# A change to a kernel

A Trainium2 kernel in Tile. Each change is traced through the code before it is run; then its result is given, and at the end why.

## The inputs

From the reference program:

~~~python
D_MODEL = 2048
BATCH = 1
SEQ = 256
DEPTH = 1
N_BRANCH = 4
BRANCH_W = 512
ML_HEADS = 4
ML_DQK = 64
ML_DV = 128
ML_CHUNK = 128
ML_CONV = 3
ATT_WINDOW = (128, 512, 2048)
ATT_DIL = (1, 4, 16)
ATT_NGROUP = 3
ATT_HEADS = 8
ATT_DH = 64
ATT_W = ATT_NGROUP * ATT_HEADS * ATT_DH
SG_CHUNK = 128
SG_GROUPS = 4
SG_DG = BRANCH_W // SG_GROUPS
POOL_WINDOWS = (2, 4, 8, 16)
POOL_DG = BRANCH_W // len(POOL_WINDOWS)
N_EGROUPS = 4
EXP_PER_GROUP = 8
N_EXPERTS = N_EGROUPS * EXP_PER_GROUP
TOP_K = 2
D_EXPERT = 512
MOE_BLOCK = 128
ALPHA = (2.0 * DEPTH) ** 0.25
BETA = (8.0 * DEPTH) ** -0.25
LN_EPS = 1e-5
NEG = -1e30
IN_SIZES = (ML_HEADS * ML_DQK, ML_HEADS * ML_DQK, ML_HEADS * ML_DV, ML_HEADS * ML_DV, 2 * 2 * ML_HEADS,
            ATT_W, ATT_W, ATT_W, BRANCH_W, BRANCH_W, BRANCH_W)
D_IN = sum(IN_SIZES)
IN_SPLITS = tuple(int(c) for c in np.cumsum(IN_SIZES)[:-1])
kernel_name = "hybrid_bidir_mlstm_dilattn_sgmlp_pool_hmoe"
_first_inputs = setup_inputs
~~~

The reference program's inputs, by name, type and shape:

~~~text
x: float32 [1, 256, 2048]
w_in: float32 [1, 2048, 7696]
ml_conv_w: float32 [1, 3, 512]
ml_gate_b: float32 [1, 2, 2, 4]
ml_norm_w: float32 [1, 512]
sg_ln_g: float32 [1, 512]
sg_ln_b: float32 [1, 512]
sg_w: float32 [1, 4, 128, 128]
sg_b: float32 [1, 4, 128]
pool_w: float32 [1, 4, 128, 128]
pool_scale: float32 [1, 512]
w_gate: float32 [1, 2048, 8192]
b_gate: float32 [1, 8192]
w_branch: float32 [1, 4, 512, 2048]
w_out: float32 [1, 2048, 2048]
ln1_g: float32 [1, 2048]
ln1_b: float32 [1, 2048]
w_router_group: float32 [1, 2048, 4]
b_router_group: float32 [1, 4]
w_router_expert: float32 [1, 2048, 32]
b_router_expert: float32 [1, 32]
w_exp_gate: float32 [1, 32, 2048, 512]
w_exp_up: float32 [1, 32, 2048, 512]
w_exp_down: float32 [1, 32, 512, 2048]
ln2_g: float32 [1, 2048]
ln2_b: float32 [1, 2048]
~~~

## The kernel

This version passes the check below. Parts that the changes do not touch are left out, as marked.

~~~python
# ... lines 1 to 4 stand in the diff
from concourse.bass import ds
from concourse.masks import make_identity
from concourse._compat import with_exitstack
F32 = mybir.dt.float32
F32R = mybir.dt.float32r
I32 = mybir.dt.int32
BF = mybir.dt.bfloat16
AF = mybir.ActivationFunctionType
OP = mybir.AluOpType
AX = mybir.AxisListType.X
PSUM = bass.MemoryType.PSUM
P = 128
T = 256
D = 2048
KT = D // P
NB = 4
NE = 32
CAP = 64
DE = 512
ALPHA = 2.0 ** 0.25
EPS = 1e-5
NEG = -1e30
MQ, MV, MO, AQ, AK, AV, SU, SV, PP = 0, 512, 1024, 1552, 3088, 4624, 6160, 6672, 7184
KC = 2
# ... lines 29 to 36 stand in the diff
WARM, START = 5, 40
@with_exitstack
def kernel_body(ctx: ExitStack, tc: tile.TileContext, a, out):
    nc = tc.nc
    V, S, G, PE = nc.vector, nc.scalar, nc.gpsimd, nc.tensor
    def pool(name, bufs=1, **kw):
        return ctx.enter_context(tc.tile_pool(name=name, bufs=bufs, **kw))
    loads_in_order = ExitStack()
    loads_in_order.enter_context(tc.manual_schedule(engines={mybir.EngineType.SP}))
    glob = pool("glob")
    dense = ctx.enter_context(ExitStack())
    pool_x = ExitStack()
    bigx = ExitStack()
    splp = dense.enter_context(tc.tile_pool(name="splp", bufs=SPLN))
    rawp = dense.enter_context(tc.tile_pool(name="rawp", bufs=RAWN))
    bigm = dense.enter_context(tc.tile_pool(name="bigm", bufs=1))
    big = bigx.enter_context(tc.tile_pool(name="big", bufs=1))
# ... lines 54 to 59 left out
    def sm(name):
        return psm.tile([P, 512], F32, tag="sm", name=name)
    def acc2(name):
        return pacc.tile([P, 1024], F32, tag="acc", name=name)
    bg = []
    def tick():
        while bg:
            try:
                next(bg[0])
                return
            except StopIteration:
                bg.pop(0)
    def drain():
        while bg:
            tick()
    zeros = splp.tile([P, P], mybir.dt.bfloat16, tag="lo", name="zeros")
    V.memset(zeros, 0.0)
    pz = sm("pz")
    for i in range(START):
        PE.matmul(pz[:, 0:P], zeros, zeros, start=True, stop=True)
    xh = big_tile("b1", F32R, "xh").rearrange("p (k t) -> p k t", k=KT)
    xl = big_tile("b2", F32R, "xl").rearrange("p (k t) -> p k t", k=KT)
    def split(hi, lo, src):
        S.activation(hi, src, AF.Copy)
        V.tensor_tensor(lo, src, hi.bitcast(F32), op=OP.subtract)
    def load_x(k0, n):
        r = rawp.tile([P, n, T], F32, tag="raw", name="xraw")
        nc.sync.dma_start(r, a["xT"].rearrange("(p k) t -> p k t", p=P)[:, k0:k0 + n])
        split(xh[:, k0:k0 + n], xl[:, k0:k0 + n], r)
    def load_split(view, k0, c0, xload=False):
# ... lines 90 to 93 left out
        n = 1 if xload and k0 == 0 else KC
        for k in range(0, KC, n):
            nc.sync.dma_start(r[:, k:k + n], view[:, k0 + k:k0 + k + n, c0:c0 + w])
            if xload:
                load_x(k0 + k, n)
            split(h[:, k:k + n], l[:, k:k + n], r[:, k:k + n])
        if xload and k0 == KT - 2 * KC:
            started.append(G.tensor_copy(glob.tile([1, 1], F32, name="mark"), r[0:1, 0, 0:1]).ins)
        return h, l
    def weight_blocks():
# ... lines 104 to 106 left out
        for c0 in IN_ORDER:
            for k0 in range(0, KT, KC):
                yield win, k0, c0, c0 == MQ
        for db in range(4):
            for n in MIXERS:
                for k0 in range(0, KT, KC):
                    yield wgv, k0, n * D + 512 * db
                for k0 in range(0, 4, KC):
                    yield a["w_branch"][n].rearrange("(k p) c -> p k c", p=P), k0, 512 * db
        for c in range(4):
            for k0 in range(0, KT, KC):
                yield wov, k0, 512 * c
    blocks = weight_blocks()
    ready, started = [], []
    def side_load(dst, src):
        with tc.issue_after(started[0]):
            nc.gpsimd.dma_start(dst, src)
    def next_block():
        while len(ready) < SPLN - 1:
            spec = next(blocks, None)
            if spec is None:
                break
            ready.append(load_split(*spec))
        return ready.pop(0)
    def dense_T(nk, rh, rl):
        ps = acc2("ps_t")
        for k0 in range(0, nk, KC):
            h, l = next_block()
            for m in range(4):
                o = ps[:, m * T:(m + 1) * T]
                for k in range(KC):
                    kk = k0 + k
                    for i, (wt, x) in enumerate(((h, rh), (h, rl), (l, rh))):
                        PE.matmul(o, wt[:, k, m * P:(m + 1) * P], x[:, kk, :],
                                  start=(kk == 0 and i == 0 and (m % 2 == 0)), stop=(kk == nk - 1 and i == 2),
                                  skip_group_check=True)
            tick()
        return ps
    def dense_N(nk, rh, rl, between=None, halves=False):
        ps = [acc2("ps_n")]
        if halves:
            ps.append(acc2("ps_n"))
        groups = [[k0] for k0 in range(0, nk, KC)]
# ... lines 150 to 152 left out
        for g in groups:
            parts = []
            for k0 in g:
                parts.append(next_block())
                if between is not None:
                    between(k0)
            for th in range(2):
                o = out[th]
                t = slice(th * P, (th + 1) * P)
                for k0, (h, l) in zip(g, parts):
                    for k in range(KC):
                        kk = k0 + k
                        for i, (x, wt) in enumerate(((rh, h), (rh, l), (rl, h))):
                            x = x[kk // 4][:, kk % 4] if isinstance(x, list) else x[:, kk]
                            PE.matmul(o, x[:, t], wt[:, k, :], start=(kk == 0 and i == 0),
                                      stop=(kk == nk - 1 and i == 2))
            for _ in g:
                tick()
        return out if halves else ps[0]
    yh = big_tile("b3", F32R, "yh").rearrange("p (n k t) -> p n k t", n=NB, k=4)
    yl = big_tile("b4", F32R, "yl").rearrange("p (n k t) -> p n k t", n=NB, k=4)
    ident = glob.tile([P, P], F32, name="ident")
    epsc = glob.tile([P, 1], F32, name="epsc")
    cols = glob.tile([P, 116], F32, name="cols")
# ... lines 177 to 180 left out
    wr = glob.tile([P, KT, 36], F32, name="wr")
    wrs = glob.tile([P, 2, 36], F32, name="wrs")
    g1k = glob.tile([P, KT], F32, name="g1k")
    b1k = glob.tile([P, KT], F32, name="b1k")
    rbias = glob.tile([1, 36], F32, name="rbias")
    def constants():
        make_identity(nc, ident)
        V.memset(epsc, EPS)
# ... lines 189 to 227 left out
    mix = mixx.enter_context(tc.tile_pool(name="mix", bufs=1, side="right"))
# ... lines 229 to 251 left out
    def mlstm_gates():
# ... lines 253 to 257 left out
        pg = sm("ps_gates")
# ... lines 259 to 267 left out
    def mlstm():
# ... lines 269 to 282 left out
        S.activation(e, e, AF.Exp, scale=-1.0)
        V.tensor_scalar(w, e, 1.0, None, op0=OP.add)
        yield
        S.activation(y, w, AF.Ln)
        V.tensor_scalar(w, w, 1.0, None, op0=OP.subtract)
        V.tensor_scalar(den, w, 0.0, None, op0=OP.is_equal)
        V.tensor_tensor(w, w, den, op=OP.add)
        yield
        V.tensor_tensor(y, y, den, op=OP.add)
        V.reciprocal(w, w)
        V.tensor_tensor(y, y, w, op=OP.mult)
        V.tensor_tensor(y, y, e, op=OP.mult)
        yield
        lf = den
        V.scalar_tensor_tensor(lf, zf, 0.0, y, op0=OP.min, op1=OP.subtract)
        fl2, zi2 = rt_("fl2"), rt_("zi2")
        for dst, src in ((fl2, lf), (zi2, zi)):
# ... lines 300 to 302 left out
        on = rt_("e")
        G.memset(on, 1.0)
        bc = rt_("w")
        V.tensor_tensor_scan(bc, on, fl2, 0.0, op0=OP.mult, op1=OP.add)
        aa = zi2
        V.tensor_tensor(aa, zi2, bc, op=OP.subtract)
        yield
        mm = rt_("y")
        V.tensor_tensor_scan(mm, aa, aa, 0.0, op0=OP.max, op1=OP.max)
        flr = rt_("fl2")
        V.tensor_tensor(flr, bc, mm, op=OP.add)
        S.activation(flr, flr, AF.Exp, scale=-1.0)
        yield
        arow, nmrow, frow = rt_("zi"), rt_("zf"), rt_("den")
        for dst, src, sc in ((arow, aa, 1.0), (nmrow, mm, -1.0), (frow, flr, 1.0)):
# ... lines 318 to 325 left out
        for dst, src in ((acol, arow), (fcol, frow)):
# ... lines 327 to 331 left out
        stat = mix.tile([P, 8, 6], F32, name="stat")
# ... lines 333 to 357 left out
        def values(h, d):
            r = 32 * d + h
            psn = sm("ps_n")
            for t in range(2):
                src = [s for s in range(2) if (s <= t if d == 0 else s >= t)]
# ... lines 363 to 439 left out
    def pooling():
# ... lines 441 to 443 left out
        for g in range(4):
# ... lines 445 to 451 left out
            src, n = pp[:, g], 272
            w = 1
            while w < 2 * h:
# ... lines 455 to 457 left out
                src, w = nx, 2 * w
# ... lines 459 to 467 left out
            split(yh[:, 3, g], yl[:, 3, g], yt)
    bg.append(constants())
    ps = dense_T(KT, xh, xl)
    V.memset(qkp[:, :, 0:1], 0.0)
    V.memset(qkp[:, :, 257:258], 0.0)
    S.activation(qkp[:, :, 1:257], ps.rearrange("p (m t) -> p m t", m=4), AF.Copy)
    bg.append(conv_silu())
    ps = dense_N(KT, xh, xl)
    V.memset(vaug[:, :, :, 128:129], 1.0)
    S.activation(vaug[:, :, :, 0:128], ps.rearrange("p (s h d) -> p s h d", s=2, h=4), AF.Copy)
    bg.append(mlstm_gates())
    ps = dense_T(KT, xh, xl)
    S.activation(m6[:, 0:1024], ps, AF.Sigmoid)
    bg.append(sg_constants())
    bg.append(mlstm())
    ps = dense_T(KT, xh, xl)
    S.activation(m6[:, 2048:3072], ps, AF.Gelu_apprx_tanh)
    ps = dense_N(KT, xh, xl)
    S.activation(m6b[:, 0:1024], ps, AF.Gelu_apprx_tanh)
    bg.append(spatial_gating())
    side_load(pw, a["pool_w"].rearrange("g c d -> c g d"))
    G.memset(pp, 0.0)
    ps = dense_T(KT, xh, xl)
    S.activation(pp[:, :, 8:264], ps.rearrange("p (m t) -> p m t", m=4), AF.Copy)
    bg.append(pooling())
# ... lines 493 to 495 left out
    def v_rows(g, vT):
        for s in range(2):
            pt = sm("pt_v")
            for m in range(4):
                PE.transpose(pt[:, m * P:(m + 1) * P], vT[:, m, s * P:(s + 1) * P], ident)
            S.activation(va[:, g, s], pt, AF.Copy)
            yield
    for g in range(3):
        ps = dense_T(KT, xh, xl)
        vT = rawp.tile([P, 4, T], F32, tag="raw", name="vT")
        for m in range(4):
            S.activation(vT[:, m].rearrange(perm_o, **pk), ps[:, m * T:(m + 1) * T].rearrange(perm_i, **pk), AF.Copy)
        bg.insert(0, v_rows(g, vT))
    drain()
    mixx.close()
    attx = ExitStack()
    att = attx.enter_context(tc.tile_pool(name="att", bufs=1, side="right", reuse_waits="tile"))
# ... lines 513 to 515 left out
    def distances():
        G.iota(jrow.rearrange(perm_o, **pk), pattern=[[1, 4], [4, 4], [16, 16]], base=0, channel_multiplier=0,
               allow_small_or_imprecise_dtypes=True)
        yield
        pt = sm("pt_j")
# ... lines 521 to 525 left out
        for s in range(2):
            dist = att.tile([P, T], F32, tag="yta", name="dist", bufs=2)
            V.tensor_scalar(dist, jrow, icol[:, s:s + 1], None, op0=OP.subtract)
# ... lines 529 to 532 left out
            dint = att.tile([P, P], I32, tag="dint", name="dint", bufs=2)
            V.tensor_copy(dint, dist[:, s * P:(s + 1) * P])
            for g, msk in ((1, 3), (2, 15)):
                o = nd[:, s, T + P * (g - 1):T + P * g]
                dm = att.tile([P, P], I32, tag="dint", name="dm", bufs=2)
                V.tensor_scalar(dm, dint, msk, None, op0=OP.bitwise_and)
                dmf = att.tile([P, P], F32, tag="sc", name="dmf", bufs=2)
# ... lines 540 to 544 left out
    bg.append(distances())
    bg.append(router_constants())
# ... lines 547 to 549 left out
    G.memset(k2.rearrange("p i g j t -> p (i g j t)").bitcast(F32), 0.0)
    for g in range(3):
        ps = dense_T(KT, xh, xl)
        for m in range(4):
            V.tensor_copy(ka[:, 4 * g + m].rearrange(perm_o, **pk), ps[:, m * T:(m + 1) * T].rearrange(perm_i, **pk))
    for g in range(3):
        ps = dense_T(KT, xh, xl)
        for m in range(4):
            S.activation(qa[:, 4 * g + m].rearrange(perm_o, **pk), ps[:, m * T:(m + 1) * T].rearrange(perm_i, **pk),
                         AF.Copy, scale=0.125)
    def attention():
        sc, pT = {}, {}
        def parts(hp):
            S.activation(q2[0], qa[:, hp:12:4], AF.Copy)
            G.tensor_tensor(q2[1], qa[:, hp:12:4], q2[0].bitcast(F32), op=OP.subtract)
            for j in range(2):
                pr = slice(64 * j, 64 * j + 64)
                S.activation(k2[pr, 0, :, j], ka[pr, hp:12:4], AF.Copy)
                G.tensor_tensor(k2[pr, 1, :, j], ka[pr, hp:12:4], k2[pr, 0, :, j].bitcast(F32), op=OP.subtract)
        def scores(hp, s):
            own = slice(s * P, (s + 1) * P)
            pss = [sm("ps_att") for _ in range(2)]
# ... lines 572 to 579 left out
            for j in range(2):
                slope = 2.0 ** (-(2 * hp + j + 1) / 3.0)
                t = att.tile([P, 512], F32, tag="sc", name="sc", bufs=2)
# ... lines 583 to 586 left out
                st = att.tile([P, 4], F32, tag="st", name="st", bufs=4)
                V.tensor_reduce(st[:, 0:1], t, axis=AX, op=OP.max, negate=True)
                S.activation(t, t, AF.Exp, bias=st[:, 0:1], accum_out=st[:, 1:2])
# ... lines 590 to 592 left out
        def turn(hp, s, j):
            if s == 0:
                pT[hp, j] = att.tile([P, 2, 512], F32, tag="pT", name="pT", bufs=3)
            ptp = sm("pt_p")
            for b in range(4):
                PE.transpose(ptp[:, b * P:(b + 1) * P], sc[hp, s, j][:, b * P:(b + 1) * P], ident)
            S.activation(pT[hp, j][:, s], ptp, AF.Copy)
        def outputs(hp):
            po = sm("ps_o")
            blocks = [(0, 0, None), (0, 1, None)] + [(g, s, s) for g in (1, 2) for s in range(2)]
            for i, (g, kt, s) in enumerate(blocks):
                b = kt if g == 0 else g + 1
                for j in range(2):
                    h = 2 * hp + j
                    pr = slice(64 * j, 64 * j + 64)
                    o = po[pr, :T].rearrange("p (s q) -> p s q", s=2) if s is None else po[pr, s * P:(s + 1) * P]
                    src = pT[hp, j][:, :, b * P:(b + 1) * P] if s is None else pT[hp, j][:, s, b * P:(b + 1) * P]
                    PE.matmul(o, va[:, g, kt, 64 * h:64 * h + 64], src, start=(i == 0), stop=(i >= 4),
                              skip_group_check=True)
            yt = att.tile([P, T], F32, tag="yta", name="yta", bufs=2)
            V.tensor_copy(yt.rearrange(perm_i, **pk), po[:, :T].rearrange(perm_o, **pk))
            split(yh[:, 1, hp], yl[:, 1, hp], yt)
# ... lines 615 to 617 left out
        for i in range(len(units) + 1):
            if i < len(units):
                scores(*units[i])
                yield
                if i % 2 and i < 7:
                    parts(units[i][0] + 1)
            if i:
                for j in range(2):
                    turn(*units[i - 1], j)
                    yield
# ... lines 628 to 634 stand in the diff
    def expert_loads():
        for p in range(NE // 2):
            for wv in (w1v, w3v):
                for k0 in range(0, KT, 2):
                    for j in range(2):
                        yield wv[2 * p + j][:, k0 * DE:(k0 + 2) * DE]
            if p == NE // 2 - 1:
                for c, w in LAST:
                    for k in range(0, 4, 1024 // w):
                        for j in range(2):
                            yield w2v[2 * p + j][:, k:k + 1024 // w, c:c + w]
                continue
            for hf in range(2):
                for k in range(4):
                    for j in range(2):
                        yield w2v[2 * p + j][:, k, hf * 1024:(hf + 1) * 1024]
    loads = list(expert_loads())
    loaded = {}
# ... lines 653 to 677 stand in the diff
        src = loads[i]
        nc.sync.dma_start(t if len(src.shape) == 2 else t.rearrange("p (k c) -> p k c", k=src.shape[1]), src)
        loaded[i] = t
    def eload():
        while used[0] not in loaded:
            prefetch()
        used[0] += 1
        return loaded.pop(used[0] - 1)
    def early():
        for i in range(EARLY[1]):
            if i >= EARLY[0] and (i - EARLY[0]) % EARLY[2] == 0:
                prefetch()
# ... lines 690 to 692 left out
    bg.append(attention())
    gat = att
    for db in range(4):
        mer = gat.tile([P, 4 * T], F32, tag="mer", name="mer")
        for i, n in enumerate(MIXERS):
            ps = dense_T(KT, xh, xl)
            sig = gat.tile([P, 4 * T], F32, tag="sig", name="sig")
            for m in range(4):
                e = n * 16 + db * 4 + m
                S.activation(sig[:, m * T:(m + 1) * T], ps[:, m * T:(m + 1) * T], AF.Sigmoid, bias=bgate[:, e:e + 1])
            if db == 0 and n == 1:
                drain()
            ps = dense_T(4, yh[:, n], yl[:, n])
# ... lines 706 to 714 left out
        if db == 0:
            attx.close()
            pool_x.close()
            rings.append(pool("ring_e", RINGS[0], side="right", reuse_waits="tile"))
            gatx = ExitStack()
            gat = gatx.enter_context(tc.tile_pool(name="gat", bufs=1, side="right", reuse_waits="tile"))
        if db == 2:
            bg.append(early())
    drain()
    gatx.close()
    bigx.close()
    x1p.append(pool("x1p", side="right", reuse_waits="tile"))
    rings.append(pool("ring_a", RINGS[1], side="right", reuse_waits="tile"))
    x1 = x1p[0].tile([P, 2, D], F32, name="x1")
    def bcast_row(dst, src, row):
        nc.gpsimd.dma_start(row, src.rearrange("(o c) -> o c", o=1))
        G.partition_broadcast(dst, row)
    stat = glob.tile([P, 2, 5, 6], F32, name="lstat")
    def ln_stats(s):
        mv = glob.tile([P, 2], F32, tag="lmv", name="lmv", bufs=2)
        rs = glob.tile([P, 2], F32, tag="lrs", name="lrs", bufs=2)
        V.bn_aggr(mv, stat[:, s, 0:4])
        S.activation(rs[:, 0:1], mv[:, 1:2], AF.Sqrt, bias=epsc)
# ... lines 738 to 740 left out
    wrp = ExitStack()
    wrt = wrp.enter_context(tc.tile_pool(name="wrt", bufs=1))
    wr2 = wrt.tile([P, 12, 72], F32R, name="wr2")
    split(wr2[:, :, 0:36], wr2[:, :, 36:72], wr[:, 0:12])
    stack = glob.tile([72, 36], F32, name="stack")
    V.tensor_tensor(stack, ident[0:72, 0:36], ident[0:72, 36:72], op=OP.add)
    pl, pl2 = sm("ps_lg"), sm("ps_lg2")
    last = [None]
    def router_products(c):
        yield
        for j in range(0, 4, 2):
            pt = sm("pt_x1")
            for i in range(2):
                for s in range(2):
                    k = 4 * c + j + i
                    PE.transpose(pt[:, i * T + s * P:i * T + (s + 1) * P], x1[:, s, k * P:(k + 1) * P], ident)
# ... lines 757 to 764 left out
        if c == 2:
            S.activation(glob.tile([P, 1], F32, tag="warm", name="warm"), stat[:, 0, 2, 1:2], AF.Sqrt, bias=epsc, scale=0.0)
            lgt = rawp.tile([72, T], F32, tag="raw", name="lgt")
            S.activation(lgt, pl2[0:72, :T], AF.Copy)
# ... lines 769 to 772 left out
    def last_router_products(s):
        pt = sm("pt_x1")
        for i in range(4):
            PE.transpose(pt[:, i * P:(i + 1) * P], x1[:, s, (12 + i) * P:(13 + i) * P], ident)
        xt = splp.tile([P, 512], F32, tag="lo", name="x1T")
        S.activation(xt, pt, AF.Copy)
        for i in range(4):
            last[0] = PE.matmul(pl[:, 36 * s:36 * s + 36], xt[:, i * P:(i + 1) * P], wr[:, 12 + i],
                                start=False, stop=(i == 3), skip_group_check=True)
    for c in range(4):
        cc = slice(512 * c, 512 * (c + 1))
        nc.gpsimd.dma_start(x1[:, :, cc], a["x"].rearrange("(s p) c -> p s c", p=P)[:, :, cc])
        ps = dense_N(KT, mh, ml, lambda k0: prefetch() if k0 in AHEAD[c] else None, halves=c == 3)
        for s in range(2):
            V.scalar_tensor_tensor(x1[:, s, cc], x1[:, s, cc], ALPHA, ps[s] if c == 3 else ps[:, 512 * s:512 * (s + 1)],
                                   op0=OP.mult, op1=OP.add)
            V.bn_stats(stat[:, s, c], x1[:, s, cc])
            if c == 3:
                last_router_products(s)
        if c < 3:
            bg.append(router_products(c))
# ... lines 794 to 817 stand in the diff
    G.iota(i64, pattern=[[1, CAP]], base=1, channel_multiplier=0, allow_small_or_imprecise_dtypes=True)
    onesb = rt.tile([P, P], BF, name="onesb")
    G.memset(onesb, 1.0)
    upper = rt.tile([P, P], BF, name="upper")
    G.affine_select(upper, onesb, pattern=[[1, P]], compare_op=OP.is_gt, fill=0.0, base=0, channel_multiplier=-1)
    r1 = lambda n: rt.tile([P, 2, 1], F32, name=n)
    def first_max(src, n, nm):
        mx, ix = r1("mx" + nm), r1("ix" + nm)
        eq = rt.tile([P, 2, n], F32, name="eq" + nm)
        V.tensor_reduce(mx, src, axis=AX, op=OP.max)
        for s in range(2):
            V.scalar_tensor_tensor(eq[:, s], src[:, s], mx[:, s], iv[:, :n], op0=OP.is_equal, op1=OP.mult)
        V.tensor_reduce(ix, eq, axis=AX, op=OP.min)
# ... lines 831 to 836 left out
    V.tensor_tensor(le.rearrange("p s (g e) -> p s g e", g=4), lg[:, :, 4:36].rearrange("p s (g e) -> p s g e", g=4),
                    gneg[:, :, :, None].to_broadcast([P, 2, 4, 8]), op=OP.add)
# ... lines 839 to 849 left out
    junk = sm("junk")
    with tc.issue_after(last[0].ins):
        for i in range(WARM):
            PE.matmul(junk, wrf[:, 0:P], wrf[:, 0:512], start=True, stop=True)
    pp_ = sm("ps_pos")
# ... lines 855 to 862 left out
    def route_weights():
        pe4 = rt.tile([P, 2, 4], F32, name="pe4")
        V.tensor_tensor(pe4, lg[:, :, 0:4], gmx.to_broadcast([P, 2, 4]), op=OP.subtract)
        S.activation(pe4, pe4, AF.Exp)
        psel = r1("psel")
        V.tensor_reduce(psel, pe4, axis=AX, op=OP.add)
        V.reciprocal(psel, psel)
        ex, w1s, w2s = r1("ex"), r1("w1s"), r1("w2s")
        V.tensor_tensor(ex, mx2, mx1, op=OP.subtract)
        S.activation(ex, ex, AF.Exp)
        V.tensor_scalar(w1s, ex, 1.0, None, op0=OP.add)
        V.reciprocal(w1s, w1s)
        V.tensor_tensor(w2s, ex, w1s, op=OP.mult)
        V.tensor_tensor(w1s, w1s, psel, op=OP.mult)
        V.tensor_tensor(w2s, w2s, psel, op=OP.mult)
        for s in range(2):
            V.tensor_scalar(wts[:, s], iv, ix2[:, s], w2s[:, s], op0=OP.is_equal, op1=OP.mult)
            V.scalar_tensor_tensor(wts[:, s], oh1[:, s], w1s[:, s], wts[:, s], op0=OP.mult, op1=OP.add)
        pc = sm("ps_cnt")
        for s in range(2):
            PE.matmul(pc[:, 0:NE], onesb, asg[:, s], start=(s == 0), stop=(s == 1))
        V.tensor_copy(cnt[:, 0:NE], pc[0:1, 0:NE])
        V.tensor_reduce(cnt[:, NE:NE + 1], pc[0:1, 0:NE], axis=AX, op=OP.max)
    lnrow = wrf[0:16, 0:512]
    for j, k in enumerate(("ln1_g", "ln1_b", "ln2_g", "ln2_b")):
        nc.gpsimd.dma_start(lnrow[4 * j:4 * j + 4], a[k].rearrange("(m c) -> m c", c=512))
    def ln_row(r):
# ... lines 890 to 901 stand in the diff
            for j in range(2):
                pg = ln_row(4 * j + c)
# ... lines 904 to 912 stand in the diff
    def affine(i, o, src, k):
        if i % 2:
            return S.activation(o, src, AF.Identity, bias=b1k[:, k:k + 1], scale=g1k[:, k:k + 1])
        return V.tensor_scalar(o, src, g1k[:, k:k + 1], b1k[:, k:k + 1], op0=OP.mult, op1=OP.add)
    def late_block(e, b):
        pcol = ex_p[0].tile([P, 2, 2], F32, tag="pcol", name="pcol")
        V.tensor_scalar(pcol[:, 0, :, None], pos[:, :, ds(e, 1)], float(b * CAP), None, op0=OP.subtract)
        V.tensor_copy(pcol[:, 1, :, None], wts[:, :, ds(e, 1)])
        oh = ex_p[0].tile([P, 2, CAP], F32, tag="oh", name="oh_l", bufs=2)
        ow = ex_p[0].tile([P, 2, CAP], F32, tag="ow", name="ow_l")
# ... lines 923 to 940 stand in the diff
                              start=(k0 + k == 0), stop=(k0 + k == KT - 1))
        hst = ex_p[0].tile([P, 2, DE], F32, tag="hs", name="hs_l")
        hs = hst[:, 0]
        S.activation(hs[:CAP], gu[:CAP, 0:512], AF.Silu)
        V.tensor_tensor(hs[:CAP], hs[:CAP], gu[:CAP, 512:1024], op=OP.mult)
        hsk = hs[:CAP].rearrange("p (f k) -> p k f", k=4)
        pt = sm("pt_l")
        for k in range(4):
            PE.transpose(pt[:, k * CAP:(k + 1) * CAP], hsk[:, k], ident[:CAP, :CAP])
        hT = hst[:, 1, :4 * CAP].rearrange("p (k c) -> p k c", k=4)
        V.tensor_copy(hT.rearrange("p k c -> p (k c)"), pt[:, :4 * CAP])
        pt = sm("pt_l2")
        for s in range(2):
            PE.transpose(pt[:CAP, s * P:(s + 1) * P], ow[:, s], ident)
        cb = ex_p[0].tile([P, 2 * P], F32, tag="cb", name="cb_l")
        V.tensor_copy(cb[:CAP], pt[:CAP, :2 * P])
# ... lines 957 to 968 stand in the diff
                    pc = sm("ps_cl")
# ... lines 970 to 1023 stand in the diff
            PE.transpose(pt[:, s * P:(s + 1) * P], ohf[s], ident)
        for s in range(2):
            PE.matmul(pt[:, 2 * P:2 * P + 2], ohf[s], wts[:, s, 2 * p:2 * p + 2], start=(s == 0), stop=(s == 1),
                      skip_group_check=True)
        cb = ex_p[0].tile([P, 2 * P], F32R, tag="cb", name="cb")
        V.tensor_copy(cb, pt[:, :2 * P])
# ... lines 1030 to 1104 stand in the diff
    def ln2_stats():
        for s in range(2):
            V.bn_aggr(lmv[:, s], stat[:, s])
        S.activation(lrs, lmv[:, :, 1], AF.Sqrt, bias=epsc)
        V.reciprocal(lrs, lrs)
        V.scalar_tensor_tensor(lnb, lmv[:, :, 0], -1.0, lrs, op0=OP.mult, op1=OP.mult)
    ln2_stats()
    loads_in_order.close()
    with tc.If(most > CAP):
        with tc.For_i(0, NE) as e:
            n = nc.values_load(cnt[0:1, ds(e, 1)], min_val=0, max_val=T)
            for b in range(1, T // CAP):
                with tc.If(n > b * CAP):
                    late_block(e, b)
        for s in range(2):
            for i, (c, w) in enumerate(LAST):
                V.bn_stats(stat[:, s, i], acc[:, s, c:c + w])
        ln2_stats()
    ctx.enter_context(tc.manual_schedule(engines={mybir.EngineType.DVE, mybir.EngineType.Pool, mybir.EngineType.SP}))
# ... lines 1124 to 1137 stand in the diff
         "b_router_expert", "w_exp_gate", "w_exp_up", "w_exp_down", "ln2_g", "ln2_b"]
def _layout(inputs):
    import numpy as _np
    arr = {n: _np.asarray(inputs[n])[0] for n in _SAME}
    arr["sg_b"] = arr["sg_b"].reshape(-1)
    x = _np.asarray(inputs["x"])[0]
    arr["x"] = x
    arr["xT"] = x.T
    arr["sg_wT"] = _np.asarray(inputs["sg_w"])[0].transpose(2, 0, 1)
    return {n: _np.ascontiguousarray(v) for n, v in arr.items()}
def kernel(**inputs):
    import numpy as _np
    import concourse.bacc as _bacc
    import concourse.tile as _tile
    from concourse import mybir as _mybir
    from concourse.bass_utils import run_bass_kernel_spmd as _run
# ... lines 1154 to 1158 left out
    out = nc.dram_tensor("out_0_dram", (T, D), F32, kind="ExternalOutput").ap()
# ... lines 1160 to 1162 left out
    return r.results[0]["out_0_dram"].reshape(1, T, D)
~~~

## The check

Each version is built for the chip and then run in the instruction-level simulator with its race detector on. The run must end, and the outputs must be finite and agree with the reference within bounds. A version can fail by a data race, a semaphore race, a deadlock, NaN or inf, wrong values, a read of memory that it has not written, or a refusal by the build. The simulator fills memory that was never written with NaN and refuses most reads of bytes that still belong to an earlier tile. Tile gives a tile its slot at its first write; tiles of one tag take their slots in the order in which the code first writes them, while other ready work may be reordered; a deadlock over slots is found when the kernel is built.

## Change 1, to the kernel above

~~~diff
--- before.py
+++ after.py
@@ -1,4 +1,5 @@
-from contextlib import ExitStack, nullcontext
+from contextlib import ExitStack
+from itertools import count
 import concourse.bass as bass
 import concourse.tile as tile
 from concourse import mybir
@@ -29,8 +30,8 @@
 RAWN, SPLN = 6, 3
 IN_ORDER = [MQ, MV, MO, SU, SV, PP] + [c + 512 * g for c in (AV, AK, AQ) for g in range(3)]
 MIXERS = 0, 2, 3, 1
-RINGS, LATE = (10, 12, 6, 1, 1, 1, 1, 1, 1), 8
-TURN = (0, 10), (1, 12), (2, 1), (6, 1), (7, 1), (2, 5), (3, 1), (4, 1), (5, 1), (8, 1)
+RINGS, LATE = (10, 16, 6, 1, 1, 1, 1), 8
+TURN = (0, 10), (1, 16), (2, 1), (4, 1), (5, 1), (2, 5), (3, 1), (6, 1)
 LAST = (0, 512), (512, 512), (1024, 512), (1536, 256), (1792, 256)
 EARLY = 24, 40, 2
 AHEAD = (0, 4, 8, 12, 14), (0, 4, 8, 12, 14), (0, 4, 8, 12), (0, 4, 8, 12)
@@ -628,7 +629,7 @@
                 if i % 2 == 0:
                     outputs(units[i - 1][0])
                     yield
-    rings, x1p, xs_p, ex_p = [], [], [], []
+    rings, x1p, xk_p, ys_p, xe_p, ex_p = [], [], [], [], [], []
     w1v = a["w_exp_gate"].rearrange("e (p k) f -> e p (k f)", p=P)
     w3v = a["w_exp_up"].rearrange("e (p k) f -> e p (k f)", p=P)
     w2v = a["w_exp_down"].rearrange("e (p k) c -> e p k c", p=P)
@@ -653,25 +654,18 @@
     used = [0]
     def places():
         turn = [i for i in TURN for i in [i[0]] * i[1]]
-        ne = sum(RINGS[:2])
-        slot = lambda i: rings[i].tile([P, 1024], F32, tag="er", name="er")
-        borrowed = 29, 30, 31, 38, 39
-        index = (i for i in range(len(loads)) if i not in borrowed)
-        for i in turn[:ne]:
-            yield next(index), slot(i)
-        acc_ = x1p[0].tile([P, 4, 1024], F32, tag="xa", name="er_acc")
-        for i in range(4):
-            yield next(index), acc_[:, i]
-        for i in turn[ne:]:
-            yield next(index), slot(i)
-        yield 29, ex_p[0].tile([P, 1024], F32, tag="hs", name="er_hs")
-        xe_ = xs_p[0].tile([P, 2, 1024], F32, tag="xe", name="er_xe")
-        yield from zip((30, 31), (xe_[:, i] for i in range(2)))
+        borrowed = 31, 38, 39
+        index = (i for i in count() if i not in borrowed)
+        for i in turn:
+            n = next(index)
+            if n == 32:
+                yield 31, ex_p[0].tile([P, 1024], F32, tag="hs", name="er_hs")
+            yield n, rings[i].tile([P, 1024], F32, tag="er", name="er")
         for i in (38, 39):
-            yield i, xs_p[0].tile([P, 1024], F32, tag="ys", name="er_ys")
+            yield i, ys_p[0].tile([P, 1024], F32, tag="ys", name="er_ys")
         while True:
             for i in turn:
-                yield next(index), slot(i)
+                yield next(index), rings[i].tile([P, 1024], F32, tag="er", name="er")
     place = places()
     def prefetch():
         i, t = next(place)
@@ -794,24 +788,32 @@
     wrp.close()
     mvs, rss = zip(*(ln_stats(s) for s in range(2)))
     dense.close()
-    xs_p.append(pool("xs", 2, reuse_waits="tile"))
+    xk_p.append(pool("xkp", reuse_waits="tile"))
+    ys_p.append(pool("ysp", 2, reuse_waits="tile"))
     rings.append(pool("ring_b", RINGS[2], reuse_waits="tile"))
+    xe_p.append(pool("xep", reuse_waits="tile"))
     for i, n in enumerate(RINGS[3:]):
         rings.append(pool(f"ring_c{i}", n, reuse_waits="tile"))
     rt = pool("rt", 1, reuse_waits="tile")
     ex_p.append(pool("ex", 1, reuse_waits="tile"))
-    x1k = x1.rearrange("p s (q k) -> p s k q", k=KT)
     lg = rt.tile([P, 2, 36], F32, name="lg")
     for s in range(2):
         V.scalar_tensor_tensor(lg[:, s], wrs[:, 0], mvs[s][:, 0:1], pl[:, s * 36:(s + 1) * 36], op0=OP.mult, op1=OP.add)
         V.scalar_tensor_tensor(lg[:, s], lg[:, s], rss[s][:, 0:1], wrs[:, 1], op0=OP.mult, op1=OP.add)
+    xk = xk_p[0].tile([P, 2, KT, P], F32, name="xk")
     for s in range(2):
         for c in range(4):
+            o = xk[:, s, :, 32 * c:32 * (c + 1)]
+            i = x1[:, s, 512 * c:512 * (c + 1)].rearrange("p (q k) -> p k q", k=KT)
+            if c < 3:
+                S.activation(o, i, AF.Identity, bias=rss[s][:, 1:2], scale=rss[s][:, 0:1])
+            else:
+                G.tensor_scalar(o, i, rss[s][:, 0:1], rss[s][:, 1:2], op0=OP.mult, op1=OP.add)
+    for c in range(4):
+        for s in range(2):
             o = x1[:, s, 512 * c:512 * (c + 1)]
-            if c < 3:
-                S.activation(o, o, AF.Identity, bias=rss[s][:, 1:2], scale=rss[s][:, 0:1])
-            else:
-                G.tensor_scalar(o, o, rss[s][:, 0:1], rss[s][:, 1:2], op0=OP.mult, op1=OP.add)
+            G.tensor_scalar(o, o, rss[s][:, 0:1], rss[s][:, 1:2], op0=OP.mult, op1=OP.add)
+    acc = x1
     iv = rt.tile([P, NE], F32, name="iv")
     G.iota(iv, pattern=[[1, NE]], base=-64, channel_multiplier=0, allow_small_or_imprecise_dtypes=True)
     i64 = rt.tile([P, CAP], F32, name="i64")
@@ -890,12 +892,19 @@
         pg = sm("ps_ln")
         PE.matmul(pg, ident[:16, r:r + 1].to_broadcast([16, P]), lnrow, start=True, stop=True)
         return pg
-    gb2 = []
+    gb2 = [], []
+    b2 = a["ln2_b"].rearrange("(o c) -> o c", o=1)
     def ln2_scale():
-        gb2.append(xs_p[0].tile([P, D], F32, tag="xe", name="g2"))
-        for c in range(4):
-            S.activation(gb2[0][:, 512 * c:512 * (c + 1)], ln_row(8 + c), AF.Copy)
-            yield
+        while len(loads) - 1 not in loaded:
+            prefetch()
+        for b in gb2:
+            b += [next(place)[1] for hf in range(2)]
+        for hf in range(2):
+            nc.sync.dma_start(gb2[1][hf], b2[:, 1024 * hf:1024 * (hf + 1)].to_broadcast([P, 1024]))
+        for hf in range(2):
+            for c in range(2):
+                S.activation(gb2[0][hf][:, 512 * c:512 * (c + 1)], ln_row(8 + 2 * hf + c), AF.Copy)
+                yield
     def residual():
         for c in range(4):
             cc = slice(512 * c, 512 * (c + 1))
@@ -904,9 +913,7 @@
                 for s in range(2):
                     o = acc[:, s, cc]
                     if j == 0:
-                        t = xs_p[0].tile([P, 512], F32, tag="ys", name="res")
-                        V.scalar_tensor_tensor(t, x1[:, s, cc], ALPHA, pg, op0=OP.mult, op1=OP.mult)
-                        V.tensor_tensor(o, o, t, op=OP.add)
+                        V.scalar_tensor_tensor(o, o, ALPHA, pg, op0=OP.mult, op1=OP.mult)
                     else:
                         V.scalar_tensor_tensor(o, pg, ALPHA, o, op0=OP.mult, op1=OP.add)
                 yield
@@ -923,18 +930,18 @@
         for s in range(2):
             V.tensor_scalar(oh[:, s], i64, pcol[:, 0, s:s + 1], None, op0=OP.is_equal)
             V.tensor_scalar(ow[:, s], oh[:, s], pcol[:, 1, s:s + 1], None, op0=OP.mult)
-        xe = rings[0].tile([P, KT, CAP], F32, tag="er", name="xe_l")
+        xe = rings[2].tile([P, KT, CAP], F32, tag="er", name="xe_l")
         for k in range(0, KT, 8):
             pd = sm("ps_dl")
             for j in range(8):
                 for s in range(2):
-                    PE.matmul(pd[:, j * CAP:(j + 1) * CAP], x1k[:, s, k + j], oh[:, s], start=(s == 0), stop=(s == 1))
+                    PE.matmul(pd[:, j * CAP:(j + 1) * CAP], xk[:, s, k + j], oh[:, s], start=(s == 0), stop=(s == 1))
             for j in range(8):
                 affine(k // 8, xe[:, k + j], pd[:, j * CAP:(j + 1) * CAP], k + j)
         gu = acc2("gu_l")
         for wv, o0 in ((w1v, 0), (w3v, 512)):
             for k0 in range(0, KT, 2):
-                wt = rings[0].tile([P, 1024], F32, tag="er", name="er_l")
+                wt = rings[2].tile([P, 1024], F32, tag="er", name="er_l")
                 nc.sync.dma_start(wt, wv[ds(e, 1), :, k0 * DE:(k0 + 2) * DE].rearrange("e p f -> (e p) f"))
                 for k in range(2):
                     PE.matmul(gu[:CAP, o0:o0 + 512], xe[:, k0 + k], wt[:, k * DE:(k + 1) * DE],
@@ -957,12 +964,12 @@
         for hf in range(2):
             py = acc2("py_l")
             for k in range(4):
-                wt = rings[0].tile([P, 1024], F32, tag="er", name="er_l")
+                wt = rings[2].tile([P, 1024], F32, tag="er", name="er_l")
                 nc.sync.dma_start(wt, w2v[ds(e, 1), :, k, hf * 1024:(hf + 1) * 1024].rearrange("e p c -> (e p) c"))
                 for c in range(2):
                     PE.matmul(py[:CAP, c * 512:(c + 1) * 512], hT[:, k], wt[:, c * 512:(c + 1) * 512],
                               start=(k == 0), stop=(k == 3))
-            ys = rings[0].tile([P, 1024], F32, tag="er", name="ys_l")
+            ys = rings[2].tile([P, 1024], F32, tag="er", name="ys_l")
             V.tensor_copy(ys[:CAP], py[:CAP])
             for s in range(2):
                 for c in range(2):
@@ -970,54 +977,49 @@
                     PE.matmul(pc, cb[:CAP, s * P:(s + 1) * P], ys[:CAP, c * 512:(c + 1) * 512], start=True, stop=True)
                     o = acc[:, s, hf * 1024 + c * 512:hf * 1024 + (c + 1) * 512]
                     V.tensor_tensor(o, o, pc, op=OP.add)
-    def dispatch(p, keep):
+    def dispatch(p):
         oh = ex_p[0].tile([P, 2, 2, CAP], F32, tag="oh", name="oh", bufs=2)
         eg = slice(2 * p, 2 * p + 2)
         V.tensor_tensor(oh, i64[:, None, None, :].to_broadcast([P, 2, 2, CAP]),
                         pos[:, :, eg, None].to_broadcast([P, 2, 2, CAP]), op=OP.is_equal)
-        xe = xs_p[0].tile([P, KT, 2, CAP], F32, tag="xe", name="xe", bufs=2)
-        keep[p] = xe, oh
-        for k in range(0, KT, 4):
-            pd = sm("ps_d")
-            for j in range(4):
-                for s in range(2):
-                    with tc.issue_after(keep["used"]) if p == 0 and k > 4 else nullcontext():
-                        PE.matmul(pd[:, j * P:(j + 1) * P], x1k[:, s, k + j], oh[:, s].rearrange("p e c -> p (e c)"),
-                                  start=(s == 0), stop=(s == 1))
-            for j in range(4):
-                keep["done", k // 4 % 2] = affine(k // 4, xe[:, k + j].rearrange("p e c -> p (e c)"), pd[:, j * P:(j + 1) * P], k + j)
-            yield
-    def gate_up(p, keep):
+        xe = xe_p[0].tile([P, KT, 2, CAP], F32, tag="xe", name="xe")
+        return xe, oh
+    def dispatch_part(p, k):
+        xe, oh = keep[p]
+        pd = sm("ps_d")
+        for j in range(4):
+            for s in range(2):
+                PE.matmul(pd[:, j * P:(j + 1) * P], xk[:, s, k + j], oh[:, s].rearrange("p e c -> p (e c)"),
+                          start=(s == 0), stop=(s == 1))
+        for j in range(4):
+            affine(k // 4, xe[:, k + j].rearrange("p e c -> p (e c)"), pd[:, j * P:(j + 1) * P], k + j)
+    def gate_up(p, beside):
         gu = acc2("gu")
         for i, o0 in enumerate((0, 512)):
             for k0 in range(0, KT, 2):
-                if (i == 1) == (p > 0) and k0 % 4 == 0:
-                    tick()
-                if 0 < p < 5 and i == 0 and k0 in (4, 10):
-                    next(res, None)
-                if p == NP - 1 and i == 0 and k0 % 4 == 0:
-                    next(scale2)
+                for f in beside.get(8 * i + k0 // 2, ()):
+                    f()
                 xe = keep[p][0]
                 wt = [eload() for j in range(2)]
                 for k in range(2):
                     for j in range(2):
-                        mm = PE.matmul(gu[64 * j:64 * j + 64, o0:o0 + 512], xe[:, k0 + k, j],
-                                       wt[j][:, k * DE:(k + 1) * DE], start=(k0 + k == 0), stop=(k0 + k == KT - 1))
-                keep["used"] = mm.ins
+                        PE.matmul(gu[64 * j:64 * j + 64, o0:o0 + 512], xe[:, k0 + k, j],
+                                  wt[j][:, k * DE:(k + 1) * DE], start=(k0 + k == 0), stop=(k0 + k == KT - 1))
         hst = ex_p[0].tile([P, 2, DE], F32, tag="hs", name="hs")
         hs = hst[:, 0]
         S.activation(hs, gu[:, 0:512], AF.Silu)
         V.tensor_tensor(hs, hs, gu[:, 512:1024], op=OP.mult)
         return hst
-    def down(p, hst, oh, last):
-        hs, hT = hst[:, 0], hst[:, 1].rearrange("p (k c) -> p k c", k=4)
-        if p == 0:
-            tick()
-        hsk = hs.rearrange("p (f k) -> p k f", k=4)
+    def turn_hidden(hst):
+        hT = hst[:, 1].rearrange("p (k c) -> p k c", k=4)
+        hsk = hst[:, 0].rearrange("p (f k) -> p k f", k=4)
         pt = sm("pt_hs")
         for k in range(4):
             PE.transpose(pt[:, k * P:(k + 1) * P], hsk[:, k], ident)
         S.activation(hT.rearrange("p k c -> p (k c)"), pt, AF.Copy)
+        return hT
+    def turn_places(p):
+        oh = keep[p][1]
         pt = sm("pt_oh")
         ohf = [oh[:, s].rearrange("p e c -> p (e c)") for s in range(2)]
         for s in range(2):
@@ -1030,75 +1032,93 @@
         ws = ex_p[0].tile([P, 1], F32, tag="ws", name="ws", bufs=2)
         for j in range(2):
             V.tensor_copy(ws[64 * j:64 * j + 64], pt[64 * j:64 * j + 64, 2 * P + j:2 * P + j + 1])
-        def weighed(src, w=512):
-            t = xs_p[0].tile([P, 2, 512], F32R, tag="ys", name="ys")
-            yh, yl = t[:, 0, 0:w], t[:, 1, 0:w]
-            S.activation(yh, src, AF.Copy, scale=ws)
-            V.scalar_tensor_tensor(yl, src, ws, yh.bitcast(F32), op0=OP.mult, op1=OP.subtract)
-            return yh, yl
-        def combine(c, ys, w=512):
-            pcs = []
-            for s in range(2):
-                pcs.append(sm("ps_c")[:, 0:w])
-                for i in range(2):
-                    PE.matmul(pcs[s], cb[:, s * P:(s + 1) * P], ys[i], start=(i == 0), stop=(i == 1))
-            for s in range(2):
-                o = acc[:, s, c:c + w]
-                if p:
-                    V.tensor_tensor(o, o, pcs[s], op=OP.add)
-                else:
-                    V.tensor_copy(o, pcs[s])
-                if last:
-                    V.bn_stats(stat[:, s, LAST.index((c, w))], o)
-        if last:
-            for c, w in LAST:
-                py = acc2("py")
-                n = 1024 // w
-                for k in range(0, 4, n):
-                    wt = [eload() for j in range(2)]
-                    for i in range(n):
-                        for j in range(2):
-                            PE.matmul(py[64 * j:64 * j + 64, 0:w], hT[:, k + i, 64 * j:64 * j + 64],
-                                      wt[j][:, i * w:(i + 1) * w], start=(k + i == 0), stop=(k + i == 3))
-                combine(c, weighed(py[:, 0:w], w), w)
-            return
-        for hf in range(2):
+        return cb, ws
+    def weighed(src, ws, w=512):
+        t = ys_p[0].tile([P, 2, 512], F32R, tag="ys", name="ys")
+        yh, yl = t[:, 0, 0:w], t[:, 1, 0:w]
+        S.activation(yh, src, AF.Copy, scale=ws)
+        V.scalar_tensor_tensor(yl, src, ws, yh.bitcast(F32), op0=OP.mult, op1=OP.subtract)
+        return yh, yl
+    def combine(c, ys, cb, w=512, last=False):
+        pcs = []
+        for s in range(2):
+            pcs.append(sm("ps_c")[:, 0:w])
+            for i in range(2):
+                PE.matmul(pcs[s], cb[:, s * P:(s + 1) * P], ys[i], start=(i == 0), stop=(i == 1))
+        for s in range(2):
+            o = acc[:, s, c:c + w]
+            V.tensor_tensor(o, o, pcs[s], op=OP.add)
+            if last:
+                V.bn_stats(stat[:, s, LAST.index((c, w))], o)
+    def down_half(hT, ws, hf):
+        py = acc2("py")
+        for k in range(4):
+            wt = [eload() for j in range(2)]
+            for c in range(2):
+                for j in range(2):
+                    PE.matmul(py[64 * j:64 * j + 64, c * 512:(c + 1) * 512], hT[:, k, 64 * j:64 * j + 64],
+                              wt[j][:, c * 512:(c + 1) * 512], start=(k == 0), stop=(k == 3))
+        return [(1024 * hf + 512 * c, weighed(py[:, c * 512:(c + 1) * 512], ws)) for c in range(2)]
+    def down_last(hT, cb, ws):
+        before = None
+        for c, w in LAST:
             py = acc2("py")
-            for k in range(4):
-                if p == 0 and hf == 1 and k < 3:
-                    tick()
+            n = 1024 // w
+            for k in range(0, 4, n):
                 wt = [eload() for j in range(2)]
-                for c in range(2):
+                for i in range(n):
                     for j in range(2):
-                        PE.matmul(py[64 * j:64 * j + 64, c * 512:(c + 1) * 512], hT[:, k, 64 * j:64 * j + 64],
-                                  wt[j][:, c * 512:(c + 1) * 512], start=(k == 0), stop=(k == 3))
-            for c in range(2):
-                combine(1024 * hf + 512 * c, weighed(py[:, c * 512:(c + 1) * 512]))
+                        PE.matmul(py[64 * j:64 * j + 64, 0:w], hT[:, k + i, 64 * j:64 * j + 64],
+                                  wt[j][:, i * w:(i + 1) * w], start=(k + i == 0), stop=(k + i == 3))
+            if before is not None:
+                combine(*before, last=True)
+            before = c, weighed(py[:, 0:w], ws, w), cb, w
+        combine(*before, last=True)
     NP = NE // 2
     keep = {}
-    res, scale2 = residual(), ln2_scale()
-    bg.append(dispatch(0, keep))
-    tick()
+    products_in_order = ExitStack()
+    products_in_order.enter_context(tc.manual_schedule(engines={mybir.EngineType.PE}))
+    keep[0] = dispatch(0)
+    for k in range(0, KT, 4):
+        dispatch_part(0, k)
+    pending = []
+    def finish():
+        while pending:
+            combine(*pending.pop(0))
     for p in range(NP):
         if p == LATE:
             most = nc.values_load(cnt[0:1, NE:NE + 1], min_val=0, max_val=T)
-        if p and p + 1 < NP:
-            bg.append(dispatch(p + 1, keep))
-        hs = gate_up(p, keep)
-        drain()
+        last = p == NP - 1
+        beside = {2: [finish]}
+        if p == 0:
+            res = residual()
+            beside |= {i: [lambda: next(res)] for i in range(4, 12)}
+            beside[3] = [route_weights]
+        if last:
+            scale2 = ln2_scale()
+            beside |= {i: [lambda: next(scale2)] for i in (8, 10, 12, 14)}
+        hst = gate_up(p, beside)
         if p == 0:
             while 39 not in loaded:
                 prefetch()
-            acc = x1p[0].tile([P, 2, D], F32, tag="xa", name="acc")
-            bg.append(dispatch(1, keep))
-            with tc.issue_after(keep["done", 0].ins), tc.issue_after(keep["done", 1].ins):
-                route_weights()
-        if p == NP - 1:
-            S.activation(glob.tile([P, 1], F32, tag="warm", name="warm2"), hs[:, 0, 0:1], AF.Sqrt, bias=epsc, scale=0.0)
-        down(p, hs, keep[p][1], p == NP - 1)
-        drain()
-    gb2.append(xs_p[0].tile([P, D], F32, tag="xe", name="b2"))
-    nc.sync.dma_start(gb2[1], a["ln2_b"].rearrange("(o c) -> o c", o=1).to_broadcast([P, D]))
+        if last:
+            S.activation(glob.tile([P, 1], F32, tag="warm", name="warm2"), hst[:, 0, 0:1], AF.Sqrt, bias=epsc, scale=0.0)
+            hT = turn_hidden(hst)
+            cb, ws = turn_places(p)
+            down_last(hT, cb, ws)
+            break
+        keep[p + 1] = dispatch(p + 1)
+        dispatch_part(p + 1, 0)
+        dispatch_part(p + 1, 4)
+        hT = turn_hidden(hst)
+        cb, ws = turn_places(p)
+        dispatch_part(p + 1, 8)
+        ys = down_half(hT, ws, 0)
+        dispatch_part(p + 1, 12)
+        for c, y in ys:
+            combine(c, y, cb)
+        pending += [(c, y, cb) for c, y in down_half(hT, ws, 1)]
+    products_in_order.close()
     lmv = ex_p[0].tile([P, 2, 2], F32, name="lmv")
     lrs = ex_p[0].tile([P, 2], F32, name="lrs")
     lnb = ex_p[0].tile([P, 2], F32, name="lnb")
@@ -1124,14 +1144,15 @@
     for i, pooled in ((0, 0), (1, 1), (2, 0), (5, 1), (3, 0), (4, 0), (7, 0), (6, 0)):
         s, c = divmod(i, 4)
         cc = slice(512 * c, 512 * (c + 1))
+        g2, bb2 = (t[c // 2][:, 512 * (c % 2):512 * (c % 2) + 512] for t in gb2)
         o = acc[:, s, cc]
         if pooled:
             S.activation(o, o, AF.Identity, bias=lnb[:, s:s + 1], scale=lrs[:, s:s + 1])
-            G.tensor_tensor(o, o, gb2[0][:, cc], op=OP.mult)
-            G.tensor_tensor(o, o, gb2[1][:, cc], op=OP.add)
+            G.tensor_tensor(o, o, g2, op=OP.mult)
+            G.tensor_tensor(o, o, bb2, op=OP.add)
         else:
-            V.scalar_tensor_tensor(o, o, lmv[:, s, 0:1], gb2[0][:, cc], op0=OP.subtract, op1=OP.mult)
-            V.scalar_tensor_tensor(o, o, lrs[:, s:s + 1], gb2[1][:, cc], op0=OP.mult, op1=OP.add)
+            V.scalar_tensor_tensor(o, o, lmv[:, s, 0:1], g2, op0=OP.subtract, op1=OP.mult)
+            V.scalar_tensor_tensor(o, o, lrs[:, s:s + 1], bb2, op0=OP.mult, op1=OP.add)
         nc.sync.dma_start(out[s * P:(s + 1) * P, cc], o)
 _SAME = ["w_in", "ml_conv_w", "ml_gate_b", "ml_norm_w", "sg_ln_g", "sg_ln_b", "sg_b", "pool_w", "pool_scale", "w_gate",
          "b_gate", "w_branch", "w_out", "ln1_g", "ln1_b", "w_router_group", "b_router_group", "w_router_expert",
~~~

### Trace

1. The diff, hunk by hunk.
 - Imports: `nullcontext` goes, `count` comes.
 - `RINGS`, `TURN`: ring_a grows from 12 to 16 slots and ring_c shrinks from six pools to four.
 - `places()`: the borrowed loads are now 31 (tag `hs`), 38 and 39 (tag `ys`). The `xa` and `xe` loans are gone and the index is endless.
 - Pools: `xs` becomes `xkp`, `ysp` and `xep`. A permuted copy `xk` of normalized x1 is made, x1 is then normalized in place, and `acc = x1`.
 - `ln2_scale`: the gain and bias rows take four ring tiles. `residual` works in place.
 - `late_block`: `rings[0]` becomes `rings[2]`, and `x1k` becomes `xk`.
 - Expert functions are split up. PE goes under `manual_schedule`; the second half's combines wait in `pending`; `beside` places side work inside `gate_up`.
 - Output: g2 and bb2 are sliced from two 1024-wide tiles each.

2. Space, per partition. On the right, x1 (16 KiB) + xa (16) + ring_a (48) = 80 KiB before; x1 (16) + ring_a (64) = 80 after. On the left, xs (2×8 + 2×4 = 24) + ring_b (24) + six ring_c (24) = 72 before. After: xk 2·16·128·4 = 16, ysp 8, ring_b 24, xep 16·2·64·4 = 8, ring_c 16, again 72. There is no growth.

3. Early loads. `early` prefetches for i = 24, 26, ..., 38, which is 8. `AHEAD` gives 5+5+4+4 = 18. The sum 26 equals 10+16, so loads 0 to 25 touch only rings 0 and 1, and both exist by then. `TURN` sums to 10+16+1+1+1+5+1+1 = 36, with each ring appearing as often as it has slots; its indices reach 6, and seven pools are appended.

4. Index order. Ring position m = 0..30 holds loads 0..30. At n == 32 load 31 is yielded first into `hs`, then m = 31..35 hold 32..36. Loads 38 and 39 go to `ys`, m = 36 holds 37, and from m = 37 the load is m+3. Does the out-of-order 37 lock anything? Its slot is that of load 0, which PE reads at the first trip of `gate_up(0)`. SP issues 38 and 39 into fresh `ys` slots beforehand. Load 31 is read in the last trip of `gate_up(0)`, before `S.activation(hs, gu[:, 0:512], AF.Silu)` takes the `hs` slot. Loads 38 and 39 are read at k = 3 of the first `down_half`, before `weighed` needs `ys`. All three loans end in time.

5. Copy `xk`. The old view is `x1k[s,k,q] = x1[s, 16q+k]`. The new input for chunk c is [P,16,32] with column 512c+16q'+k = 16(32c+q')+k, and the output is `xk[:, s, :, 32c:32c+32]`, also [P,16,32]. The permutations agree. ScalarE and GpSimd touch only SBUF here, which is legal. The in-place writes follow the raw reads in the code, so Tile orders that write after read. The logits `lg` read `pl` and statistics, not x1.

6. Does acc hold the residual before the first sum? `residual` has 4×2 = 8 yields, and positions 4..11 of `gate_up(0)` call `next(res)` eight times. Each chunk gets o·ALPHA·g, then + ALPHA·b, the same value as the old separate path. The first `combine` is after `gate_up(0)`, since `finish` at position 2 of p = 0 finds `pending` empty. So `V.tensor_tensor(o, o, pcs[s], op=OP.add)` always adds onto a finished residual.

7. `route_weights` now runs at position 3 of `gate_up(0)`. It writes `wts` and `cnt`. The first reader of `wts` is `turn_places(0)`, and `cnt` is loaded at p = 8. Both come later.

8. PE in written order: can it block on its own later work? In a middle trip, p = 7: `gate_up(7)` reads xe(7). `dispatch_part(8, 0)` then writes the single `xe` slot through `affine`, after all reads of xe(7) in PE order. `oh` has two buffers: oh(8) reuses that of 6, while `turn_places(7)` reads oh(7). `down_half(.,0)` fills both `ys` buffers, and two combines empty them before `down_half(.,1)` fills them again. Those stay pending until position 2 of `gate_up(8)`, ahead of the next `weighed`. `cb(7)` is last read there, and `cb(8)` is written only in `turn_places(8)`. `hst(7)` is last read in the second `down_half`, and hst(8) is written after `gate_up(8)`. Written order is itself feasible for every shown tag, so no cycle forms.

9. PSUM. `gu` and each `py` are released by their DVE and ACT readers before a later one needs the slot. `dispatch_part` opens a group per 128-column block only after the previous block's s = 1 matmul. A start clears bits, not data, as the Trainium skill's PSUM page states, so finished blocks survive. The halves j = 0 and 1 of `gu` lie in different quadrants.

10. Last pair. Loads number 16·48 = 768. `LAST` gives 3·4 + 2·2 = 16, the same as an ordinary pair. p = 15 begins at load 720, and position 8 is reached with 736 loads consumed. `ln2_scale` then issues everything through 767 (m = 764) and takes m = 765..768 for gb2. Each slot's previous tenant is at m−36: m = 729..732, loads 732..735. These were read by positions 6 and 7, just before. Could one slot too many be held? Loads 736..767 plus four gb2 tiles make exactly 36, one full turn, so every ring fits. `index` is now `count()`, so 768 and beyond do not end the generator.

11. Does `late_block` meet gb2? m = 765 is turn place 9, ring 0; 766..768 are places 10..12, ring 1. `late_block` uses `rings[2]`, six slots: one for xe, the rest for weights and `ys`. All of ring 2's loads were consumed by then. No gb2 byte is overwritten, and five free slots let the stream advance.

12. gb2 contents. `b += [...]` extends each list in place. The bias halves are written by two SP broadcasts; the gain halves by four activations, at positions 8, 10, 12 and 14, matching four yields. The final slices use c // 2 and c % 2 with width 512, consistent with 1024-wide halves.

13. `down_last`: `before` is (c, ys, cb, w), matching `combine(c, ys, cb, w, last)`. At most one pair of weighed values waits, and the final `combine(*before, last=True)` closes chunk five. `bn_stats` thus covers all of `LAST`. Pending from p = 14 is finished at position 2 of p = 15, before any of these.

14. Names. `last` is rebound from a list to a bool in the loop. Its list uses, `last_router_products` and `tc.issue_after(last[0].ins)`, run earlier, and `combine` has its own parameter. The removed `keep["used"]` and `keep["done"]` have no remaining printed reader; neither has `nullcontext`. Whether a left-out line uses it is not shown.

15. Weighing. The riskiest new access is gb2 taking ring slots while the last 32 loads are outstanding. It closes on the exact count 32 + 4 = 36, with `for b in gb2` run only after position 7. Next is deferred `combine`, closed by `beside = {2: [finish]}`. No fault was found, so the forecast is a pass; the remaining doubt lies in left-out lines and the PE ordering.

Verdict before the run: it passes the check (chance of passing: 86 in 100).

### Result

The version passed the check. It also gave the right result on a Trainium2 chip.

## Why change 1 passed

A near version deadlocked:

~~~text
DeadlockException: Deadlock detected!
Tile xe_l_15748 (needed by I-15711, BassTileConditionalBlock from kernel.py::1130) is waiting for a slot of tag 'er' of pool 'ring_e' (bufs=10); only 4 of that tag's slots are held (by b2_15698, b2_15700, g2_15456, g2_15495), but this control-flow block can't start until as many are free as its body uses.
If the tiles on a line above must be live at the same time, raise bufs= for their tag or give some of them another tag.
  line 1178, in kernel: with _tile.TileContext(nc, schedule_with_timeline_sim=True) as tc:
~~~

From that version to this one (the hunks that bear on the fault; 2 others are left out):

~~~diff
--- before.py
+++ after.py
@@ -655,5 +656,5 @@
         turn = [i for i in TURN for i in [i[0]] * i[1]]
         borrowed = 31, 38, 39
-        index = (i for i in range(len(loads)) if i not in borrowed)
+        index = (i for i in count() if i not in borrowed)
         for i in turn:
             n = next(index)
@@ -892,8 +893,14 @@
         PE.matmul(pg, ident[:16, r:r + 1].to_broadcast([16, P]), lnrow, start=True, stop=True)
         return pg
-    gb2 = [[], []]
+    gb2 = [], []
+    b2 = a["ln2_b"].rearrange("(o c) -> o c", o=1)
     def ln2_scale():
+        while len(loads) - 1 not in loaded:
+            prefetch()
+        for b in gb2:
+            b += [next(place)[1] for hf in range(2)]
         for hf in range(2):
-            gb2[0].append(rings[0].tile([P, 1024], F32, tag="er", name="g2"))
+            nc.sync.dma_start(gb2[1][hf], b2[:, 1024 * hf:1024 * (hf + 1)].to_broadcast([P, 1024]))
+        for hf in range(2):
             for c in range(2):
                 S.activation(gb2[0][hf][:, 512 * c:512 * (c + 1)], ln_row(8 + 2 * hf + c), AF.Copy)
@@ -924,5 +931,5 @@
             V.tensor_scalar(oh[:, s], i64, pcol[:, 0, s:s + 1], None, op0=OP.is_equal)
             V.tensor_scalar(ow[:, s], oh[:, s], pcol[:, 1, s:s + 1], None, op0=OP.mult)
-        xe = rings[0].tile([P, KT, CAP], F32, tag="er", name="xe_l")
+        xe = rings[2].tile([P, KT, CAP], F32, tag="er", name="xe_l")
         for k in range(0, KT, 8):
             pd = sm("ps_dl")
@@ -935,5 +942,5 @@
         for wv, o0 in ((w1v, 0), (w3v, 512)):
             for k0 in range(0, KT, 2):
-                wt = rings[0].tile([P, 1024], F32, tag="er", name="er_l")
+                wt = rings[2].tile([P, 1024], F32, tag="er", name="er_l")
                 nc.sync.dma_start(wt, wv[ds(e, 1), :, k0 * DE:(k0 + 2) * DE].rearrange("e p f -> (e p) f"))
                 for k in range(2):
@@ -958,10 +965,10 @@
             py = acc2("py_l")
             for k in range(4):
-                wt = rings[0].tile([P, 1024], F32, tag="er", name="er_l")
+                wt = rings[2].tile([P, 1024], F32, tag="er", name="er_l")
                 nc.sync.dma_start(wt, w2v[ds(e, 1), :, k, hf * 1024:(hf + 1) * 1024].rearrange("e p c -> (e p) c"))
                 for c in range(2):
                     PE.matmul(py[:CAP, c * 512:(c + 1) * 512], hT[:, k], wt[:, c * 512:(c + 1) * 512],
                               start=(k == 0), stop=(k == 3))
-            ys = rings[0].tile([P, 1024], F32, tag="er", name="ys_l")
+            ys = rings[2].tile([P, 1024], F32, tag="er", name="ys_l")
             V.tensor_copy(ys[:CAP], py[:CAP])
             for s in range(2):
@@ -1113,8 +1120,4 @@
         pending += [(c, y, cb) for c, y in down_half(hT, ws, 1)]
     products_in_order.close()
-    b2 = a["ln2_b"].rearrange("(o c) -> o c", o=1)
-    for hf in range(2):
-        gb2[1].append(rings[0].tile([P, 1024], F32, tag="er", name="b2"))
-        nc.sync.dma_start(gb2[1][hf], b2[:, 1024 * hf:1024 * (hf + 1)].to_broadcast([P, 1024]))
     lmv = ex_p[0].tile([P, 2, 2], F32, name="lmv")
     lrs = ex_p[0].tile([P, 2], F32, name="lrs")
~~~

The tightest place is the end of the run, where the gain and bias rows of the last norm sit in ring slots while the conditional overflow path also wants ring slots. In the near version `gb2` took its four tiles straight from `rings[0]` and `late_block` took `xe_l`, `er_l` and `ys_l` from `rings[0]` too. The message gives the rule: the block "can't start until as many are free as its body uses". It lists only 4 of 10 slots held, by two b2 and two g2 tiles, which the output loop reads after the block, so they cannot be freed before it; the body likely counts all ten.

Here `late_block` uses `rings[2]`, tag `er`, six slots. The `gb2` tiles come from `next(place)` after load 767, ring positions 765 to 768 modulo 36, which are 9 to 12: one slot of ring 0 and three of ring 1. Nothing live after the pairs sits in ring 2, so all six of its slots come free. Drawing from `place` also keeps each row tile in turn behind the weight loads, once `count()` lets the index run past the last load.

The trace in hindsight. The forecast was right; step 11 decided it, by placing gb2 in rings 0 and 1 and `late_block` in ring 2. Its "five free slots let the stream advance" is an incomplete reason: the message's rule is that as many slots as the body uses must be free before the block starts, and step 11 shows all six are. Step 15 names "gb2 taking ring slots while the last 32 loads are outstanding" as riskiest; the near version broke instead on gb2 held across the conditional block. Step 14 leaves `nullcontext` to left-out lines; the pass settles it. The pass also settles the doubt that step 15 leaves about the PE ordering, which step 8 had argued is feasible. The counts 36, 764 and 765 to 768 recount correctly.

To carry over. When tiles that the body of a Tile conditional block does not use stay live across the block, check that they leave free as many slots of each tag and pool as the body uses, since the block starts only when as many slots are free as its body needs.
